# A change to a kernel

A Trainium2 kernel in raw Bass. Each change is traced through the code before it is run; then its result is given, and at the end why.

## The inputs

From the reference program:

~~~python
D_MODEL = 1024
BATCH = 1
SEQ = 1024
DEPTH = 1
SB_HEADS = 8
SB_HEAD_DIM = 64
SB_WIDTH = SB_HEADS * SB_HEAD_DIM
SB_QBLOCK = 128
DN_HEADS = 8
DN_KEY_DIM = 64
DN_VAL_DIM = 128
DN_QK_WIDTH = DN_HEADS * DN_KEY_DIM
DN_V_WIDTH = DN_HEADS * DN_VAL_DIM
DN_CONV_CH = 2 * DN_QK_WIDTH + DN_V_WIDTH
DN_CONV_WIDTH = 4
DN_CHUNK = 64
D_FF = 2816
FFN_CONV_WIDTH = 3
NORM_EPS = 1e-6
L2_EPS = 1e-6
IN_SIZES = (3 * SB_WIDTH, DN_CONV_CH, DN_V_WIDTH, DN_HEADS, DN_HEADS, 2 * D_MODEL)
IN_WIDTH = int(sum(IN_SIZES))
IN_SPLITS = tuple(int(s) for s in np.cumsum(IN_SIZES)[:-1])
kernel_name = "hybrid_stickbreak_gdn_convffn_block"
_drawn_inputs = setup_inputs
def setup_inputs(seed: int = 0) -> dict:
    key = jax.random.key(seed)
    ks = jax.random.split(key, 24)
    f32 = jnp.float32
    nrm = lambda k, shape, fan_in: jax.random.normal(k, shape, f32) * (fan_in ** -0.5)
    gain = lambda k, shape: 1.0 + 0.02 * jax.random.normal(k, shape, f32)
    x = jax.random.normal(ks[0], (BATCH, SEQ, D_MODEL), f32)
    c = jax.random.normal(ks[1], (BATCH, D_MODEL), f32)
    w_ada = nrm(ks[2], (DEPTH, D_MODEL, 6 * D_MODEL), D_MODEL)
    b_ada = 0.02 * jax.random.normal(ks[3], (DEPTH, 6 * D_MODEL), f32)
    norm1_w = gain(ks[4], (DEPTH, D_MODEL))
    w_in = nrm(ks[5], (DEPTH, D_MODEL, IN_WIDTH), D_MODEL)
    dn_conv_w = nrm(ks[6], (DEPTH, DN_CONV_WIDTH, DN_CONV_CH), DN_CONV_WIDTH)
    dn_A_log = jnp.log(jax.random.uniform(ks[7], (DEPTH, DN_HEADS), f32, 1.0, 16.0))
    dt = jnp.exp(jax.random.uniform(ks[8], (DEPTH, DN_HEADS), f32, jnp.log(0.001), jnp.log(0.1)))
    dn_dt_bias = dt + jnp.log(-jnp.expm1(-dt))
    dn_norm_w = gain(ks[9], (DEPTH, DN_VAL_DIM))
    w_proj_sb = nrm(ks[10], (DEPTH, SB_WIDTH, D_MODEL), SB_WIDTH)
    w_proj_dn = nrm(ks[11], (DEPTH, DN_V_WIDTH, D_MODEL), DN_V_WIDTH)
    w_out = nrm(ks[12], (DEPTH, D_MODEL, D_MODEL), D_MODEL)
    norm2_w = gain(ks[13], (DEPTH, D_MODEL))
    w_ffn_in = nrm(ks[14], (DEPTH, D_MODEL, 2 * D_FF), D_MODEL)
    ffn_conv_w = nrm(ks[15], (DEPTH, FFN_CONV_WIDTH, 2 * D_FF), FFN_CONV_WIDTH)
    ffn_conv_b = 0.02 * jax.random.normal(ks[16], (DEPTH, 2 * D_FF), f32)
    w_ffn_out = nrm(ks[17], (DEPTH, D_FF, D_MODEL), D_FF)
    final_norm_w = gain(ks[18], (D_MODEL,))
    return {"x": x, "c": c, "w_ada": w_ada, "b_ada": b_ada, "norm1_w": norm1_w, "w_in": w_in,
            "dn_conv_w": dn_conv_w, "dn_A_log": dn_A_log, "dn_dt_bias": dn_dt_bias,
            "dn_norm_w": dn_norm_w, "w_proj_sb": w_proj_sb, "w_proj_dn": w_proj_dn, "w_out": w_out,
            "norm2_w": norm2_w, "w_ffn_in": w_ffn_in, "ffn_conv_w": ffn_conv_w,
            "ffn_conv_b": ffn_conv_b, "w_ffn_out": w_ffn_out, "final_norm_w": final_norm_w}
def setup_inputs(seed=0):
    import zlib
    import numpy as np
    out = dict(_drawn_inputs(seed))
    spreads = {}
    factors = {'norm1_w': 4.805,
     'dn_norm_w': 8.0,
     'norm2_w': 12.351,
     'ffn_conv_b': 15.165,
     'final_norm_w': 8.489}
    for name, (base, spread) in spreads.items():
        noise = np.random.default_rng([zlib.crc32(name.encode()), seed]).standard_normal(out[name].shape)
        drawn = base * np.exp(spread * noise) if base else spread * noise
        out[name] = __import__('jax').numpy.asarray(drawn.astype(out[name].dtype))
    for name, factor in factors.items():
        out[name] = (out[name] * factor).astype(out[name].dtype)
    return out
~~~

## The kernel

This version passes the check below. Parts that the changes do not touch are left out, as marked.

~~~python
import concourse.bass as bass
from concourse import mybir
from contextlib import ExitStack
F32 = mybir.dt.float32
F32R = mybir.dt.float32r
BF16 = mybir.dt.bfloat16
ALU = mybir.AluOpType
ACT = mybir.ActivationFunctionType
AX = mybir.AxisListType
P = 128
D = 1024
S = 1024
KD = D // P
HALF = 512
EPS = 1e-6
HEADS = 8
N_PROJ = 53
B_DN, B_Z, B_SB, B_GATE = 1, 17, 25, 37
W_EXTRA = 4
BLK = KD * P + W_EXTRA
D_FF = 2816
KF = D_FF // P
NEG = -1e30
C_IDENT, C_ONES, C_ONES64, C_INCL, C_STRICT, C_SEL = 0, 128, 256, 384, 512, 640
# ... lines 25 to 28 left out
def three(hi_w, lo_w, hi_x, lo_x):
    return ((hi_w, hi_x), (hi_w, lo_x), (lo_w, hi_x))
def as_f32(ap):
    return ap.bitcast(F32)
class Scope:
    def __init__(self, nc, name, side="left"):
        self.nc, self.name, self.side, self.stack = nc, name, side, ExitStack()
        self.signals = []
    def sb(self, name, shape, dt=F32):
        return self.stack.enter_context(self.nc.sbuf_tensor(f"{self.name}_{name}", shape, dt, side=self.side))
    def ps(self, name, shape, dt=F32):
        return self.stack.enter_context(self.nc.psum_tensor(f"{self.name}_ps_{name}", shape, dt))
    def sem(self, name):
        signal = self.stack.enter_context(self.nc.semaphore(f"{self.name}_{name}"))
        self.signals.append(signal)
        return signal
    def sems(self, name, n):
        return [self.sem(f"{name}{i}") for i in range(n)]
    def close(self):
        self.stack.close()
        for signal in self.signals:
            self.nc.sync.sem_clear(signal)
def project_a(nc, g, d):
    ph = Scope(nc, "pa")
    PIECE = 4
    xT = ph.sb("xT", [P, KD, S])
    wa, acc = ph.sb("wa", [P, 2, PIECE, D]), ph.sb("acc", [P, 2, D])
    sq, std, rstd = ph.sb("sq", [P, 2, S]), ph.sb("std", [P, S]), ph.sb("rstd", [P, S])
    hf = ph.sb("hf", [P, 2, S])
    c_in = ph.sb("c_in", [P, KD])
    raw = ph.sb("raw", [P, 2, BLK])
    w_hi = ph.sb("w_hi", [P, 2, KD, P], F32R)
    w_lo = ph.sb("w_lo", [P, 2, KD, P], F32R)
    taps = ph.sb("taps", [P, 2, W_EXTRA])
    stage = ph.sb("stage", [P, 2, S])
    ps = [ph.ps(f"s{i}", [P, S]) for i in range(2)]
    ps_ss, ps_mod = ph.ps("ss", [P, S]), ph.ps("mod", [P, 3 * KD])
    ld_small, ld_c, ld_x, ld_a = ph.sem("ld_small"), ph.sem("ld_c"), ph.sems("ld_x", KD), ph.sems("ld_a", 2)
    ld, st = ph.sems("ld", 2), ph.sems("st", 2)
    c_done, acc_free, acc_done, eps_set = (ph.sem(n) for n in ("c_done", "acc_free", "acc_done", "eps_set"))
    sq_done, ss_done, std_done, rstd_done = (ph.sem(n) for n in ("sq_done", "ss_done", "std_done", "rstd_done"))
    mod_done, step, xn_done = (ph.sem(n) for n in ("mod_done", "step", "xn_done"))
    act_h, dve_h, hh_done, hl_done = (ph.sem(n) for n in ("act_h", "dve_h", "hh_done", "hl_done"))
    hi_done, lo_done, mm_done, out_done = (ph.sem(n) for n in ("hi_done", "lo_done", "mm_done", "out_done"))
    scaled, conv = ph.sem("scaled"), ph.sem("conv")
    block = ph.stack.enter_context(nc.Block())
# ... lines 75 to 84 left out
        def block_io(j, s, load=True):
# ... lines 86 to 117 left out
        def split(j, s):
            n = 2 * j + s
            act.wait_ge(ld[s], 16 * (j + 1))
            if not (isinstance(n, int) and n < 2):
                act.wait_ge(mm_done, n - 1)
            act.activation(w_hi[:, s], raw[:, s, 0:KD * P].rearrange("p (k m) -> p k m", k=KD), ACT.Copy)\
               .then_inc(hi_done, 1)
# ... lines 125 to 166 left out
        def low(j, s):
            n = 2 * j + s
            pool.wait_ge(hi_done, n + 1)
            if not (isinstance(n, int) and n < 2):
                pool.wait_ge(out_done, n - 1)
            pool.tensor_tensor(w_lo[:, s], raw[:, s, 0:KD * P].rearrange("p (k m) -> p k m", k=KD),
                               as_f32(w_hi[:, s]), ALU.subtract)
            pool.tensor_copy(taps[:, s], raw[:, s, KD * P:BLK]).then_inc(lo_done, 1)
# ... lines 175 to 247 left out
        def product(n, s, first=False):
            pe.wait_ge(lo_done, n + 1)
            if not first:
                pe.wait_ge(out_done, n - 1)
            for k in range(KD):
                if isinstance(n, int) and n == 0:
                    pe.wait_ge(hl_done, k + 1)
                hi, lo = w_hi[:, s, k], w_lo[:, s, k]
                for i, (w, x) in enumerate(three(hi, lo, g.h_hi[:, k], g.h_lo[:, k])):
                    for t in range(2):
                        mm = pe.matmul(ps[s][:, t * HALF:(t + 1) * HALF], w, x[:, t * HALF:(t + 1) * HALF],
                                       start=k == 0 and i == 0, stop=k == KD - 1 and i == 2)
            mm.then_inc(mm_done, 1)
# ... lines 261 to 284 left out
def stick(nc, g, d):
    ph = Scope(nc, "stick")
    PAIRS, TILES, UNITS = HEADS // 2, S // P, 16
# ... lines 288 to 302 left out
    ld_qk, ld_v, st = ph.sem("ld_qk"), ph.sem("ld_v"), ph.sems("st", 2)
    setup, high_done, low_done, bf_done = (ph.sem(n) for n in ("setup", "high_done", "low_done", "bf_done"))
    z_done, rest_done, beta_done, scan_done, w_done = (ph.sem(n) for n in ("z_done", "rest_done", "beta_done", "scan_done", "w_done"))
    t_done, hi_done, lo_done, av_done, o_done = (ph.sem(n) for n in ("t_done", "hi_done", "lo_done", "av_done", "o_done"))
    block = ph.stack.enter_context(nc.Block())
# ... lines 308 to 329 left out
        def load(p):
            for raw, b in ((q_raw, B_SB + p), (k_raw, B_SB + PAIRS + p)):
                for h in range(2):
                    for copy in range(2):
                        sp.dma_start(raw[copy * 64:copy * 64 + 64, h], d["proj"][b][h * 64:h * 64 + 64]).then_inc(ld_qk, 16)
            sp.dma_start(v_raw[:], d["proj"][B_SB + 2 * PAIRS + p]).then_inc(ld_v, 16)
# ... lines 336 to 409 left out
    def _(pool):
        pool.memset(as_f32(v_hi[:, 0]), 0.0).then_inc(setup, 1)
        pool.memset(as_f32(v_lo[:, 0]), 0.0).then_inc(setup, 1)
        pool.memset(rest[:, :, S:S + 1], 1.0).then_inc(setup, 1)
        for n in range(ALL):
            s, o = n % SLOTS, start(n)
            pool.wait_ge(beta_done, n + 1)
            pool.wait_ge(scan_done, n + 1)
            if n < 1:
                pool.wait_ge(setup, 3)
            pool.tensor_tensor(beta[:, s, o:S], beta[:, s, o:S], rest[:, s, o + 1:S + 1], ALU.mult)\
                .then_inc(w_done, 1)
            if n == 0:
                pool.memset(as_f32(v_hi[:, 1]), 0.0).then_inc(setup, 1)
            if n == 1:
                pool.memset(as_f32(v_lo[:, 1]), 0.0).then_inc(setup, 1)
# ... lines 426 to 449 left out
        def low(n):
            h, t0 = where(n)[1], n % 4 * P
            for no, j0, w in group_tiles(n):
                dve.wait_ge(hi_done, no + 1)
                dve.tensor_tensor(a_lo[:, h, j0:j0 + w, t0:t0 + P], ps_t[no % 2][:, 0:w],
                                  as_f32(a_hi[:, h, j0:j0 + w, t0:t0 + P]), ALU.subtract).then_inc(lo_done, 1)
# ... lines 456 to 534 left out
TILES = S // P
# ... lines 536 to 542 left out
        for _, (n, q) in zip(range(count), ticks):
# ... lines 544 to 636 left out
def project_b(nc, g, d):
    ph = Scope(nc, "pb")
# ... lines 639 to 641 left out
    raw = ph.sb("raw", [P, 2, KD * P])
    w_hi = ph.sb("w_hi", [P, 2, KD, P], F32R)
    w_lo = ph.sb("w_lo", [P, 2, KD, P], F32R)
    stage = ph.sb("stage", [P, 2, HALF])
    ps = [ph.ps(f"s{i}", [P, HALF]) for i in range(2)]
    ld, st = ph.sems("ld", 2), ph.sems("st", 2)
    hi_done, lo_done, mm_done, out_done = (ph.sem(n) for n in ("hi_done", "lo_done", "mm_done", "out_done"))
# ... lines 649 to 655 left out
    def area(first, pattern=None, count=1, **dims):
        cols = arena[:, int(first * S):int((first + count) * S)]
# ... lines 658 to 662 left out
    XR, RING = 4, 4
    x = area(0, "p (s n) -> p s n", count=XR, s=XR)
    sq = area(4, "p (s n) -> p s n", count=2, s=2)
# ... lines 666 to 671 left out
    part, part_late = area(20), area(21)
# ... lines 673 to 685 left out
    ss, std, rstd = ph.sb("ss", [P, HEADS]), ph.sb("std", [P, HEADS]), ph.sb("rstd", [P, HEADS])
# ... lines 687 to 695 left out
    ld_x, st_r = ph.sems("ld_x", XR), ph.sems("st_r", RING)
    sq_done, ss_done, norm_done, rn_done, n_done = (ph.sem(n) for n in ("sq_done", "ss_done", "norm_done", "rn_done", "n_done"))
    bc_done, kt_done, vt_done, b_used, c_used, ring_full = (
        ph.sem(n) for n in ("bc_done", "kt_done", "vt_done", "b_used", "c_used", "ring_full"))
    gu_done, diff_done, exp_done, mask_done, prod_done, tile_done = (
        ph.sem(n) for n in ("gu_done", "diff_done", "exp_done", "mask_done", "prod_done", "tile_done"))
# ... lines 702 to 706 left out
    o_done, o_copied, sum_done, std_done, rstd_done, on_done = (
        ph.sem(n) for n in ("o_done", "o_copied", "sum_done", "std_done", "rstd_done", "on_done"))
    block = ph.stack.enter_context(nc.Block())
# ... lines 710 to 771 left out
        for dst, src in ((rows["b"], ab[0:HEADS]), (rows["a"], ab[HEADS:2 * HEADS]),
                         (beta_sys[:], ab[0:HEADS].rearrange("h (c i) -> (h c) i", i=CHUNK)), (rows["reset"], d["reset"])):
# ... lines 774 to 842 left out
        def split(n):
            act.wait_ge(ld[n % 2], 16 * (n // 2 + 1))
            if n >= 2:
                act.wait_ge(mm_done, 2 * (n - 1))
            act.activation(w_hi[:, n % 2], raw[:, n % 2].rearrange("p (k m) -> p k m", k=KD), ACT.Copy)\
               .then_inc(hi_done, 1)
# ... lines 849 to 942 left out
        def low(n):
            pool.wait_ge(hi_done, n + 1)
            pool.tensor_tensor(w_lo[:, n % 2], raw[:, n % 2].rearrange("p (k m) -> p k m", k=KD),
                               as_f32(w_hi[:, n % 2]), ALU.subtract).then_inc(lo_done, 1)
# ... lines 947 to 1168 left out
    def _(pe):
# ... lines 1170 to 1183 left out
        for kind, *index in ORDER:
# ... lines 1185 to 1244 left out
            elif kind == "weights":
# ... lines 1246 to 1251 left out
                cols = slice(t * P, (t + 1) * P)
# ... lines 1253 to 1310 left out
            elif kind == "write":
                n, = index
                t, c = n // 2, n % 2
                frm = slice(c * CHUNK, (c + 1) * CHUNK)
                pe.wait_ge(vn_done, n + 1)
                for h in range(HEADS):
                    half = slice(h % 2 * DK, h % 2 * DK + DK)
# ... lines 1318 to 1323 left out
                                       start=False, stop=True, skip_group_check=True)
                    mm.then_inc(o_done, 1)
    ph.close()
def merge(nc, g, d):
    ph = Scope(nc, "merge")
    KA, KB = HEADS // 2, KD
# ... lines 1330 to 1340 stand in the diff
    @block.sync
    def _(sp):
        def load_w(m):
            if m >= 2:
                sp.wait_ge(lo_done, m - 1)
            sp.dma_start(raw[:, m % 2], d["w_merge"][m]).then_inc(ld[m % 2], 16)
        def load_gates(m):
            if m >= 2:
                sp.wait_ge(out_done, m - 1)
            for i in range(2):
# ... lines 1351 to 1360 stand in the diff
        for m in range(2, KD):
            load_w(m)
            load_gates(m)
    @block.scalar
    def _(act):
        def split(m):
            act.wait_ge(ld[m % 2], 16 * (m // 2 + 1))
            if m >= 2:
                act.wait_ge(mm_done, m - 1)
# ... lines 1370 to 1377 stand in the diff
    def _(pool):
        def low(m):
            pool.wait_ge(hi_done, m + 1)
            pool.tensor_tensor(w_lo[:, m % 2].rearrange("p k n -> p (k n)"), raw[:, m % 2],
                               as_f32(w_hi[:, m % 2].rearrange("p k n -> p (k n)")), ALU.subtract).then_inc(lo_done, 1)
        low(0)
# ... lines 1384 to 1399 stand in the diff
            for i in range(2):
                gate = gates[:, m % 2, i]
                dve.tensor_tensor(gate, ps[m % 2][i][:], gate, ALU.mult).then_inc(part_done, 1)
    @block.tensor
    def _(pe):
        for m in range(KD):
            s = m % 2
            pe.wait_ge(lo_done, m + 1)
            if m >= 2:
                pe.wait_ge(part_done, 2 * (m - 1))
            for k in range(K):
                if m == 0:
                    pe.wait_ge(ol_done, k + 1)
                branch, first, last = (0, 0, KA - 1) if k < KA else (1, KA, K - 1)
                for i, (w, x) in enumerate(three(w_hi[:, s, k], w_lo[:, s, k], o_hi[:, k], o_lo[:, k])):
                    for t in range(2):
                        cols = slice(t * HALF, (t + 1) * HALF)
                        mm = pe.matmul(ps[s][branch][:, cols], w, x[:, cols], start=k == first and i == 0,
# ... lines 1418 to 1556 stand in the diff
            act.wait_ge(ld[s], 16 * j + 16)
            if not first:
                act.wait_ge(mm_done, 2 * j + s - 1)
            act.activation(w_hi[:, s], raw[:, s, 0:KD * P].rearrange("p (k m) -> p k m", k=KD), ACT.Copy)\
               .then_inc(hi_done, 1)
# ... lines 1562 to 1634 stand in the diff
    MB = 4
    W = MB * P
    raw = ph.sb("raw", [P, 2, W])
    w_hi, w_lo = ph.sb("w_hi", [P, 2, W], F32R), ph.sb("w_lo", [P, 2, W], F32R)
    y_hi, y_lo = ph.sb("y_hi", [P, 2, S], F32R), ph.sb("y_lo", [P, 2, S], F32R)
    x3 = ph.sb("x3", [P, KD, S])
    sq, total, rstd = ph.sb("sq", [P, S]), ph.sb("total", [P, S]), ph.sb("rstd", [P, S])
    ps = [ph.ps(f"m{m}", [P, S]) for m in range(MB)]
    ld, ld_x, st = ph.sems("ld", 2), ph.sem("ld_x"), ph.sem("st")
    wh_done, wl_done, yh_done, yl_done, mm_done, last_done, x3_done = (
        ph.sem(n) for n in ("wh_done", "wl_done", "yh_done", "yl_done", "mm_done", "last_done", "x3_done"))
# ... lines 1646 to 1652 stand in the diff
        def load(n, s):
            src = w[n] if isinstance(n, int) else w[bass.ds(n, 1)].rearrange("o p n -> p (o n)")
            sp.dma_start(raw[:, s], src).then_inc(ld[s], 16)
        load(0, 0)
        load(1, 1)
        sp.dma_start(x3[:], d["x2"].rearrange("m p n -> p m n")).then_inc(ld_x, 16)
        with sp.Fori(0, KF - 1) as j:
            for s in range(2):
                sp.wait_ge(wl_done, 2 * j + s + 1)
                load(2 * j + s + 2, s)
        for m in range(KD):
            sp.wait_ge(out_done, m + 1)
            sp.dma_start(d["out"][m], x3[:, m]).then_inc(st, 16)
# ... lines 1666 to 1692 stand in the diff
        act.activation(sq[:], ps[0][:], ACT.Sqrt, scale=1.0 / D, bias=g.eps[:]).then_inc(std_done, 1)
    @block.gpsimd
    def _(pool):
        pool.memset(total[:], 0.0).then_inc(add_done, 1)
        with pool.Fori(0, KF) as j:
            for s in range(2):
                pool.wait_ge(wh_done, 2 * j + s + 1)
                pool.tensor_tensor(w_lo[:, s], raw[:, s], as_f32(w_hi[:, s]), ALU.subtract).then_inc(wl_done, 1)
        for m in range(KD):
            pool.wait_ge(sq_done, m + 1)
            pool.wait_ge(add_done, m + 1)
# ... lines 1704 to 1712 stand in the diff
                n = grp * MB + m
                dve.wait_ge(last_done, n + 1)
                if n == 0:
# ... lines 1716 to 1730 stand in the diff
        dve.wait_ge(rstd_done, 1)
        for m in range(KD):
            dve.scalar_tensor_tensor(x3[:, m], x3[:, m], g.small["norms"][:, 2 * KD + m:2 * KD + m + 1], rstd[:],
                                     ALU.mult, ALU.mult).then_inc(out_done, 1)
    @block.tensor
    def _(pe):
        def step(n, s, grp, first=False, last=False):
            pe.wait_ge(wl_done, n + 1)
            pe.wait_ge(yl_done, n + 1)
            for m in range(MB):
                if first and grp:
                    pe.wait_ge(x3_done, m + 1)
                cut = slice(m * P, (m + 1) * P)
                for i, (w, x) in enumerate(three(w_hi[:, s, cut], w_lo[:, s, cut], y_hi[:, s], y_lo[:, s])):
                    for t in range(2):
                        cols = slice(t * HALF, (t + 1) * HALF)
                        mm = pe.matmul(ps[m][:, cols], w, x[:, cols], start=first and i == 0, stop=last and i == 2)
# ... lines 1748 to 1761 left out
        for t in range(2):
            cols = slice(t * HALF, (t + 1) * HALF)
# ... lines 1764 to 1775 left out
def build(nc, d):
    with ExitStack() as stack:
        sb = lambda name, shape, dt=F32: stack.enter_context(nc.sbuf_tensor(name, shape, dt))
        g = Shared()
        g.const = sb("const", [P, C_RESET])
        g.eps = sb("eps", [P, 1])
        g.c_act = sb("c_act", [P, KD])
        g.mod = sb("mod", [P, 6 * KD])
        g.small = {"b_ada": sb("b_ada", [P, 6 * KD]), "norms": sb("norms", [P, 3 * KD]),
                   "dn_norm": sb("dn_norm", [P, 1]), "dn_head": sb("dn_head", [HEADS, 2])}
        def hidden(scope, n):
            g.h_hi = scope.sb(f"{n}_hi", [P, KD, S], F32R)
            g.h_lo = scope.sb(f"{n}_lo", [P, KD, S], F32R)
        scope = Scope(nc, "h1")
        hidden(scope, "h1")
        project_a(nc, g, d)
# ... lines 1792 to 1807 stand in the diff
def constants():
    import numpy as np
    t = np.zeros((P, C_END), np.float32)
    i, j = np.arange(P)[:, None], np.arange(P)[None]
    chunk = i // 64 == j // 64
    t[:, C_IDENT:C_IDENT + P] = i == j
    t[:, C_ONES:C_ONES + P] = 1
# ... lines 1815 to 1824 left out
def kernel(x, c, w_ada, b_ada, norm1_w, w_in, dn_conv_w, dn_A_log, dn_dt_bias, dn_norm_w,
# ... lines 1826 to 1832 left out
    def blocks(w, cols, extra=None, pad=0):
        out = []
        for b, c0 in enumerate(cols):
            part = w[:, c0:c0 + P].reshape(-1, P, P).transpose(1, 0, 2).reshape(P, -1)
# ... lines 1837 to 1839 left out
    sb, ab = 12 * P, 36 * P
    cols = [ab] + [sb + b * P for b in range(24)] + [b * P for b in range(12)] + [ab + 16 + b * P for b in range(16)]
    conv = np.asarray(dn_conv_w)[0].T.reshape(16, P, W_EXTRA)
# ... lines 1843 to 1877 left out
~~~

## The check

Each version is built for the chip and then run in the instruction-level simulator with its race detector on. The run must end, and the outputs must be finite and agree with the reference within bounds. A version can fail by a data race, a semaphore race, a deadlock, NaN or inf, wrong values, a read of memory that it has not written, or a refusal by the build. The simulator fills memory that was never written with NaN and refuses most reads of bytes that still belong to an earlier tile.

## Change 1, to the kernel above

~~~diff
--- before.py
+++ after.py
@@ -1330,11 +1330,12 @@
     K = KA + KB
     raw = ph.sb("raw", [P, 2, K * P])
     w_hi, w_lo = ph.sb("w_hi", [P, 2, K, P], F32R), ph.sb("w_lo", [P, 2, K, P], F32R)
-    o_raw = ph.sb("o_raw", [P, 2, S])
+    OR = 4
+    o_raw = ph.sb("o_raw", [P, OR, S])
     o_hi, o_lo = ph.sb("o_hi", [P, K, S], F32R), ph.sb("o_lo", [P, K, S], F32R)
     gates = ph.sb("gates", [P, 2, 2, S])
     ps = [[ph.ps(f"s{s}_{i}", [P, S]) for i in range(2)] for s in range(2)]
-    ld, ld_g, ld_o = ph.sems("ld", 2), ph.sems("ld_g", 2), ph.sems("ld_o", 2)
+    ld, ld_g, ld_o = ph.sems("ld", 2), ph.sems("ld_g", 2), ph.sems("ld_o", OR)
     oh_done, ol_done, hi_done, lo_done, mm_done, part_done, out_done = (
         ph.sem(n) for n in ("oh_done", "ol_done", "hi_done", "lo_done", "mm_done", "part_done", "out_done"))
     block = ph.stack.enter_context(nc.Block())
@@ -1351,10 +1352,10 @@
                 sp.dma_start(gates[:, m % 2, i], d["proj"][B_GATE + i * KD + m]).then_inc(ld_g[m % 2], 16)
         load_w(0)
         for k in range(K):
-            if k >= 2:
-                sp.wait_ge(ol_done, k - 1)
+            if k >= OR:
+                sp.wait_ge(ol_done, k - OR + 1)
             src = d["o_a"][k] if k < KA else d["o_b"][k - KA]
-            sp.dma_start(o_raw[:, k % 2], src).then_inc(ld_o[k % 2], 16)
+            sp.dma_start(o_raw[:, k % OR], src).then_inc(ld_o[k % OR], 16)
         load_w(1)
         load_gates(0)
         load_gates(1)
@@ -1370,8 +1371,8 @@
             act.activation(w_hi[:, m % 2].rearrange("p k n -> p (k n)"), raw[:, m % 2], ACT.Copy).then_inc(hi_done, 1)
         split(0)
         for k in range(K):
-            act.wait_ge(ld_o[k % 2], 16 * (k // 2 + 1))
-            act.activation(o_hi[:, k], o_raw[:, k % 2], ACT.Copy).then_inc(oh_done, 1)
+            act.wait_ge(ld_o[k % OR], 16 * (k // OR + 1))
+            act.activation(o_hi[:, k], o_raw[:, k % OR], ACT.Copy).then_inc(oh_done, 1)
         for m in range(1, KD):
             split(m)
     @block.gpsimd
@@ -1384,16 +1385,16 @@
         for m in range(1, KD):
             low(m)
             pool.wait_ge(part_done, 2 * m)
-            pool.tensor_tensor(g.merged[:, m - 1], gates[:, (m - 1) % 2, 0], gates[:, (m - 1) % 2, 1], ALU.add)\
+            pool.tensor_tensor(g.y_a[:, m - 1], gates[:, (m - 1) % 2, 0], gates[:, (m - 1) % 2, 1], ALU.add)\
                 .then_inc(out_done, 1)
         pool.wait_ge(part_done, 2 * KD)
-        pool.tensor_tensor(g.merged[:, KD - 1], gates[:, (KD - 1) % 2, 0], gates[:, (KD - 1) % 2, 1], ALU.add)\
+        pool.tensor_tensor(g.y_a[:, KD - 1], gates[:, (KD - 1) % 2, 0], gates[:, (KD - 1) % 2, 1], ALU.add)\
             .then_inc(out_done, 1)
     @block.vector
     def _(dve):
         for k in range(K):
             dve.wait_ge(oh_done, k + 1)
-            dve.tensor_tensor(o_lo[:, k], o_raw[:, k % 2], as_f32(o_hi[:, k]), ALU.subtract).then_inc(ol_done, 1)
+            dve.tensor_tensor(o_lo[:, k], o_raw[:, k % OR], as_f32(o_hi[:, k]), ALU.subtract).then_inc(ol_done, 1)
         for m in range(KD):
             dve.wait_ge(mm_done, m + 1)
             dve.wait_ge(ld_g[m % 2], 32 * (m // 2 + 1))
@@ -1418,139 +1419,51 @@
                                        stop=k == last and i == 2)
             mm.then_inc(mm_done, 1)
     ph.close()
-def output(nc, g, d):
-    ph = Scope(nc, "out")
-    raw = ph.sb("raw", [P, 2, KD * P])
-    w_hi, w_lo = ph.sb("w_hi", [P, 2, KD, P], F32R), ph.sb("w_lo", [P, 2, KD, P], F32R)
-    hi, lo = g.h_hi, g.h_lo
-    x2 = ph.sb("x2", [P, KD, S])
-    sq, total = ph.sb("sq", [P, S]), ph.sb("total", [P, S])
-    hf = ph.sb("hf", [P, 2, S])
-    ps = [ph.ps(f"s{s}", [P, S]) for s in range(2)]
-    ps_ss = ph.ps("ss", [P, S])
-    ld, ld_x, st = ph.sems("ld", 2), ph.sems("ld_x", KD), ph.sem("st")
-    mh_done, ml_done, hi_done, lo_done, mm_done, x2_done = (
-        ph.sem(n) for n in ("mh_done", "ml_done", "hi_done", "lo_done", "mm_done", "x2_done"))
-    sq_done, add_done, ss_done, std_done, rstd_done = (
-        ph.sem(n) for n in ("sq_done", "add_done", "ss_done", "std_done", "rstd_done"))
-    xn_done, h_done, hh_done, hl_done = (ph.sem(n) for n in ("xn_done", "h_done", "hh_done", "hl_done"))
-    block = ph.stack.enter_context(nc.Block())
-    @block.sync
-    def _(sp):
-        for m in range(KD):
-            if m >= 2:
-                sp.wait_ge(lo_done, m - 1)
-            sp.dma_start(raw[:, m % 2], d["w_out"][m]).then_inc(ld[m % 2], 16)
-            sp.dma_start(x2[:, m], d["xT"][m]).then_inc(ld_x[m], 16)
-        for m in range(KD):
-            sp.wait_ge(x2_done, m + 1)
-            sp.dma_start(d["x2"][m], x2[:, m]).then_inc(st, 16)
-        sp.wait_ge(st, 16 * KD)
-    @block.scalar
-    def _(act):
-        def split(m):
-            act.wait_ge(ld[m % 2], 16 * (m // 2 + 1))
-            if m >= 2:
-                act.wait_ge(mm_done, m - 1)
-            act.activation(w_hi[:, m % 2].rearrange("p k n -> p (k n)"), raw[:, m % 2], ACT.Copy).then_inc(hi_done, 1)
-        split(0)
-        for k in range(KD):
-            act.activation(hi[:, k], g.merged[:, k], ACT.Copy).then_inc(mh_done, 1)
-        for m in range(KD):
-            if m + 1 < KD:
-                split(m + 1)
-            act.wait_ge(x2_done, m + 1)
-            if m:
-                act.wait_ge(add_done, m + 1)
-            act.activation(sq[:], x2[:, m], ACT.Square).then_inc(sq_done, 1)
-        act.wait_ge(ss_done, 1)
-        act.activation(sq[:], ps_ss[:], ACT.Sqrt, scale=1.0 / D, bias=g.eps[:]).then_inc(std_done, 1)
-        for k in range(KD):
-            act.wait_ge(xn_done, k + 1)
-            if k >= 2:
-                act.wait_ge(hl_done, k - 1)
-            act.activation(hf[:, k % 2], hf[:, k % 2], ACT.Identity, scale=g.mod[:, 4 * KD + k:4 * KD + k + 1],
-                           bias=g.mod[:, 3 * KD + k:3 * KD + k + 1]).then_inc(h_done, 1)
-            act.wait_ge(h_done, k + 1)
-            act.activation(g.h_hi[:, k], hf[:, k % 2], ACT.Copy).then_inc(hh_done, 1)
-    @block.gpsimd
-    def _(pool):
-        def low(m):
-            pool.wait_ge(hi_done, m + 1)
-            pool.tensor_tensor(w_lo[:, m % 2].rearrange("p k n -> p (k n)"), raw[:, m % 2],
-                               as_f32(w_hi[:, m % 2].rearrange("p k n -> p (k n)")), ALU.subtract).then_inc(lo_done, 1)
-        pool.memset(total[:], 0.0).then_inc(add_done, 1)
-        low(0)
-        for m in range(KD):
-            if m + 1 < KD:
-                low(m + 1)
-            pool.wait_ge(sq_done, m + 1)
-            pool.wait_ge(add_done, m + 1)
-            pool.tensor_tensor(total[:], total[:], sq[:], ALU.add).then_inc(add_done, 1)
-        pool.wait_ge(rstd_done, 1)
-        for k in range(KD):
-            if k >= 2:
-                pool.wait_ge(hl_done, k - 1)
-            pool.tensor_tensor(hf[:, k % 2], x2[:, k], total[:], ALU.mult).then_inc(xn_done, 1)
-    @block.vector
-    def _(dve):
-        for k in range(KD):
-            dve.wait_ge(mh_done, k + 1)
-            dve.tensor_tensor(lo[:, k], g.merged[:, k], as_f32(hi[:, k]), ALU.subtract).then_inc(ml_done, 1)
-        for m in range(KD):
-            dve.wait_ge(mm_done, m + 1)
-            dve.wait_ge(ld_x[m], 16)
-            dve.scalar_tensor_tensor(x2[:, m], ps[m % 2][:], g.mod[:, 2 * KD + m:2 * KD + m + 1], x2[:, m],
-                                     ALU.mult, ALU.add).then_inc(x2_done, 1)
-        dve.wait_ge(std_done, 1)
-        dve.reciprocal(total[:], sq[:]).then_inc(rstd_done, 1)
-        for k in range(KD):
-            dve.wait_ge(hh_done, k + 1)
-            dve.tensor_tensor(g.h_lo[:, k], hf[:, k % 2], as_f32(g.h_hi[:, k]), ALU.subtract).then_inc(hl_done, 1)
-    @block.tensor
-    def _(pe):
-        for m in range(KD):
-            s = m % 2
-            pe.wait_ge(lo_done, m + 1)
-            if m >= 2:
-                pe.wait_ge(x2_done, m - 1)
-            for k in range(KD):
-                if m == 0:
-                    pe.wait_ge(ml_done, k + 1)
-                for i, (w, x) in enumerate(three(w_hi[:, s, k], w_lo[:, s, k], hi[:, k], lo[:, k])):
-                    for t in range(2):
-                        cols = slice(t * HALF, (t + 1) * HALF)
-                        mm = pe.matmul(ps[s][:, cols], w, x[:, cols], start=k == 0 and i == 0,
-                                       stop=k == KD - 1 and i == 2)
-            mm.then_inc(mm_done, 1)
-        pe.wait_ge(add_done, KD + 1)
-        for t in range(2):
-            cols = slice(t * HALF, (t + 1) * HALF)
-            mm = pe.matmul(ps_ss[:, cols], g.const[:, C_ONES:C_ONES + P], total[:, cols], start=True, stop=True)
-        mm.then_inc(ss_done, 1)
-    ph.close()
-def ffn_up(nc, g, d):
+def output_and_up(nc, g, d):
     ph = Scope(nc, "up")
     raw = ph.sb("raw", [P, 2, BLK])
     w_hi, w_lo = ph.sb("w_hi", [P, 2, KD, P], F32R), ph.sb("w_lo", [P, 2, KD, P], F32R)
     taps = ph.sb("taps", [P, 2, W_EXTRA])
     u = ph.sb("u", [P, 2, S])
+    hi, lo = g.h_hi, g.h_lo
+    merged = g.y_a
+    x2, xn = g.y_b[:, 0:KD], g.y_b[:, KD:KD + 3]
+    sq, total = g.y_b[:, KD + 3], g.y_b[:, KD + 4]
     ps = [ph.ps(f"s{s}", [P, S]) for s in range(2)]
-    ld = ph.sems("ld", 2)
+    ps_ss = ph.ps("ss", [P, S])
+    ld, ld_x, st = ph.sems("ld", 2), ph.sems("ld_x", KD), ph.sem("st")
+    mh_done, ml_done, x2_done, scaled_x = (ph.sem(n) for n in ("mh_done", "ml_done", "x2_done", "scaled_x"))
+    sq_done, add_done, ss_done, std_done, rstd_done = (
+        ph.sem(n) for n in ("sq_done", "add_done", "ss_done", "std_done", "rstd_done"))
+    xn_pool, xn_dve, hh_done, hl_done = (ph.sem(n) for n in ("xn_pool", "xn_dve", "hh_done", "hl_done"))
     hi_done, lo_done, mm_done, scaled, conv, gate_done, y_done = (
         ph.sem(n) for n in ("hi_done", "lo_done", "mm_done", "scaled", "conv", "gate_done", "y_done"))
     block = ph.stack.enter_context(nc.Block())
+    J0, J1 = KD // 2, KD // 2 + KF
+    ON_DVE = (0, 3, 6)
+    def normalised(k):
+        return (xn_dve, ON_DVE.index(k) + 1) if k in ON_DVE else (xn_pool, k - sum(j < k for j in ON_DVE) + 1)
     @block.sync
     def _(sp):
         def load(n, s):
-            src = d["w_up"][n] if isinstance(n, int) else d["w_up"][bass.ds(n, 1)].rearrange("o p n -> p (o n)")
+            src = d["w_up"][n - KD] if isinstance(n, int) else d["w_up"][bass.ds(n - KD, 1)].rearrange("o p n -> p (o n)")
             sp.dma_start(raw[:, s], src).then_inc(ld[s], 16)
-        load(0, 0)
-        load(1, 1)
-        with sp.Fori(0, KF - 1) as j:
+        for m in range(KD):
+            if m >= 2:
+                sp.wait_ge(lo_done, m - 1)
+            sp.dma_start(raw[:, m % 2, 0:KD * P], d["w_out"][m]).then_inc(ld[m % 2], 16)
+            sp.dma_start(x2[:, m], d["xT"][m]).then_inc(ld_x[m], 16)
+        for s in range(2):
+            sp.wait_ge(lo_done, KD - 1 + s)
+            load(KD + s, s)
+        for m in range(KD):
+            sp.wait_ge(x2_done, m + 1)
+            sp.dma_start(d["x2"][m], x2[:, m]).then_inc(st, 16)
+        with sp.Fori(J0, J1 - 1) as j:
             for s in range(2):
                 sp.wait_ge(lo_done, 2 * j + s + 1)
                 load(2 * j + s + 2, s)
+        sp.wait_ge(st, 16 * KD)
     @block.scalar
     def _(act):
         def split(j, s, first=False):
@@ -1562,73 +1475,161 @@
         def scale(j, s, first=False):
             act.wait_ge(mm_done, 2 * j + s + 1)
             if not first:
-                act.wait_ge(y_done, j)
+                act.wait_ge(y_done, j - J0)
             act.activation(u[:, s], ps[s][:], ACT.Identity, scale=taps[:, s, 2:3], bias=taps[:, s, 3:4])\
                .then_inc(scaled, 1)
         def silu(j):
-            act.wait_ge(conv, 4 * j + 2)
+            act.wait_ge(conv, 4 * (j - J0) + 2)
             act.activation(u[:, 0], u[:, 0], ACT.Silu).then_inc(gate_done, 1)
         split(0, 0, True)
-        split(0, 1, True)
-        scale(0, 0, True)
-        split(1, 0)
-        silu(0)
-        scale(0, 1, True)
-        with act.Fori(1, KF - 1) as j:
+        for k in range(KD):
+            act.activation(hi[:, k], merged[:, k], ACT.Copy).then_inc(mh_done, 1)
+        for m in range(KD):
+            if m + 1 < KD:
+                split((m + 1) // 2, (m + 1) % 2, m == 0)
+            act.wait_ge(x2_done, m + 1)
+            if m:
+                act.wait_ge(add_done, m + 1)
+            act.activation(sq, x2[:, m], ACT.Square).then_inc(sq_done, 1)
+        split(J0, 0)
+        act.wait_ge(ss_done, 1)
+        act.activation(sq, ps_ss[:], ACT.Sqrt, scale=1.0 / D, bias=g.eps[:]).then_inc(std_done, 1)
+        act.wait_ge(st, 16 * KD)
+        for k in range(KD):
+            act.activation(x2[:, k], x2[:, k], ACT.Copy, scale=g.mod[:, 4 * KD + k:4 * KD + k + 1]).then_inc(scaled_x, 1)
+            if k == KD - 1:
+                split(J0, 1)
+            if k >= 3:
+                high_h2 = k - 3
+                act.wait_ge(*normalised(high_h2))
+                act.activation(hi[:, high_h2], xn[:, high_h2 % 3], ACT.Identity, bias=g.mod[:, 3 * KD + high_h2:3 * KD + high_h2 + 1])\
+                   .then_inc(hh_done, 1)
+        for k in range(KD - 3, KD):
+            act.wait_ge(*normalised(k))
+            act.activation(hi[:, k], xn[:, k % 3], ACT.Identity, bias=g.mod[:, 3 * KD + k:3 * KD + k + 1])\
+               .then_inc(hh_done, 1)
+        scale(J0, 0, True)
+        split(J0 + 1, 0)
+        silu(J0)
+        scale(J0, 1, True)
+        with act.Fori(J0 + 1, J1 - 1) as j:
             split(j, 1)
             scale(j, 0)
             split(j + 1, 0)
             silu(j)
             scale(j, 1)
-        split(KF - 1, 1)
-        scale(KF - 1, 0)
-        silu(KF - 1)
-        scale(KF - 1, 1)
+        split(J1 - 1, 1)
+        scale(J1 - 1, 0)
+        silu(J1 - 1)
+        scale(J1 - 1, 1)
     @block.gpsimd
     def _(pool):
-        def low(j, s, first=False):
-            pool.wait_ge(hi_done, 2 * j + s + 1)
-            if not first:
-                pool.wait_ge(conv, 4 * (j - 1) + 2 * s + 2)
+        def low(j, s):
             pool.tensor_tensor(w_lo[:, s], raw[:, s, 0:KD * P].rearrange("p (k m) -> p k m", k=KD),
                                as_f32(w_hi[:, s]), ALU.subtract)
             pool.tensor_copy(taps[:, s], raw[:, s, KD * P:BLK]).then_inc(lo_done, 1)
-        low(0, 0, True)
-        low(0, 1, True)
-        with pool.Fori(1, KF) as j:
-            low(j, 0)
-            low(j, 1)
+        def low_out(m):
+            pool.wait_ge(hi_done, m + 1)
+            pool.tensor_tensor(w_lo[:, m % 2], raw[:, m % 2, 0:KD * P].rearrange("p (k m) -> p k m", k=KD),
+                               as_f32(w_hi[:, m % 2]), ALU.subtract).then_inc(lo_done, 1)
+        pool.memset(total, 0.0).then_inc(add_done, 1)
+        low_out(0)
+        for m in range(KD):
+            if m + 1 < KD:
+                low_out(m + 1)
+            if m < KD - 1:
+                pool.wait_ge(sq_done, m + 1)
+                pool.wait_ge(add_done, m + 1)
+                pool.tensor_tensor(total, total, sq, ALU.add).then_inc(add_done, 1)
+        pool.wait_ge(hi_done, KD + 1)
+        low(J0, 0)
+        pool.wait_ge(rstd_done, 1)
+        for k in range(KD):
+            if k in ON_DVE:
+                continue
+            if k >= 3:
+                pool.wait_ge(hl_done, k - 2)
+            pool.wait_ge(scaled_x, k + 1)
+            pool.tensor_tensor(xn[:, k % 3], x2[:, k], total, ALU.mult).then_inc(xn_pool, 1)
+        pool.wait_ge(hi_done, KD + 2)
+        low(J0, 1)
+        with pool.Fori(J0 + 1, J1) as j:
+            for s in range(2):
+                pool.wait_ge(hi_done, 2 * j + s + 1)
+                pool.wait_ge(conv, 4 * (j - J0 - 1) + 2 * s + 2)
+                low(j, s)
     @block.vector
     def _(dve):
-        with dve.Fori(0, KF) as j:
+        for k in range(KD):
+            dve.wait_ge(mh_done, k + 1)
+            dve.tensor_tensor(lo[:, k], merged[:, k], as_f32(hi[:, k]), ALU.subtract).then_inc(ml_done, 1)
+        for m in range(KD):
+            dve.wait_ge(mm_done, m + 1)
+            dve.wait_ge(ld_x[m], 16)
+            dve.scalar_tensor_tensor(x2[:, m], ps[m % 2][:], g.mod[:, 2 * KD + m:2 * KD + m + 1], x2[:, m],
+                                     ALU.mult, ALU.add).then_inc(x2_done, 1)
+        dve.wait_ge(std_done, 1)
+        dve.reciprocal(total, sq).then_inc(rstd_done, 1)
+        dve.wait_ge(rstd_done, 1)
+        def normalise(k):
+            if k >= 3:
+                dve.wait_ge(hl_done, k - 2)
+            dve.wait_ge(scaled_x, k + 1)
+            dve.tensor_tensor(xn[:, k % 3], x2[:, k], total, ALU.mult).then_inc(xn_dve, 1)
+        normalise(0)
+        for k in range(KD):
+            dve.wait_ge(hh_done, k + 1)
+            dve.scalar_tensor_tensor(lo[:, k], xn[:, k % 3], g.mod[:, 3 * KD + k:3 * KD + k + 1], as_f32(hi[:, k]),
+                                     ALU.add, ALU.subtract).then_inc(hl_done, 1)
+            if k + 3 in ON_DVE:
+                normalise(k + 3)
+        def gated(j, y):
             for s in range(2):
-                dve.wait_ge(scaled, 2 * j + s + 1)
+                dve.wait_ge(scaled, 2 * (j - J0) + s + 1)
                 for back in (1, 2):
                     if back == 2:
-                        dve.wait_ge(conv, 4 * j + 2 * s + 1)
+                        dve.wait_ge(conv, 4 * (j - J0) + 2 * s + 1)
                     dve.scalar_tensor_tensor(u[:, s, back:S], ps[s][:, 0:S - back], taps[:, s, 2 - back:3 - back],
                                              u[:, s, back:S], ALU.mult, ALU.add).then_inc(conv, 1)
-            dve.wait_ge(conv, 4 * j + 4)
-            dve.wait_ge(gate_done, j + 1)
-            dve.tensor_tensor(g.y[:, bass.ds(j, 1)], u[:, 0:1], u[:, 1:2], ALU.mult).then_inc(y_done, 1)
+            dve.wait_ge(conv, 4 * (j - J0) + 4)
+            dve.wait_ge(gate_done, j - J0 + 1)
+            dve.tensor_tensor(y, u[:, 0:1], u[:, 1:2], ALU.mult).then_inc(y_done, 1)
+        with dve.Fori(J0, J0 + KD) as j:
+            gated(j, g.y_a[:, bass.ds(j - J0, 1)])
+        with dve.Fori(J0 + KD, J1) as j:
+            gated(j, g.y_b[:, bass.ds(j - (J0 + KD), 1)])
     @block.tensor
     def _(pe):
-        def product(j, s, first=False):
-            pe.wait_ge(lo_done, 2 * j + s + 1)
-            if not first:
-                pe.wait_ge(conv, 4 * (j - 1) + 2 * s + 2)
+        def product(n, s, ready=None):
             for k in range(KD):
+                if ready is not None:
+                    pe.wait_ge(ready, k + 1)
                 for i, (w, x) in enumerate(three(w_hi[:, s, k], w_lo[:, s, k], g.h_hi[:, k], g.h_lo[:, k])):
                     for t in range(2):
                         cols = slice(t * HALF, (t + 1) * HALF)
                         mm = pe.matmul(ps[s][:, cols], w, x[:, cols], start=k == 0 and i == 0,
                                        stop=k == KD - 1 and i == 2)
             mm.then_inc(mm_done, 1)
-        product(0, 0, True)
-        product(0, 1, True)
-        with pe.Fori(1, KF) as j:
-            product(j, 0)
-            product(j, 1)
+        for m in range(KD):
+            pe.wait_ge(lo_done, m + 1)
+            if m >= 2:
+                pe.wait_ge(x2_done, m - 1)
+            product(m, m % 2, ml_done if m == 0 else None)
+        for i, (part, ready) in enumerate(((total, add_done), (sq, sq_done))):
+            pe.wait_ge(ready, KD)
+            for t in range(2):
+                cols = slice(t * HALF, (t + 1) * HALF)
+                mm = pe.matmul(ps_ss[:, cols], g.const[:, C_ONES:C_ONES + P], part[:, cols], start=i == 0, stop=i == 1)
+        mm.then_inc(ss_done, 1)
+        for s in range(2):
+            pe.wait_ge(lo_done, KD + s + 1)
+            pe.wait_ge(x2_done, KD - 1 + s)
+            product(KD + s, s, hl_done if s == 0 else None)
+        with pe.Fori(J0 + 1, J1) as j:
+            for s in range(2):
+                pe.wait_ge(lo_done, 2 * j + s + 1)
+                pe.wait_ge(conv, 4 * (j - J0 - 1) + 2 * s + 2)
+                product(2 * j + s, s)
     ph.close()
 def ffn_down(nc, g, d):
     ph = Scope(nc, "down")
@@ -1646,7 +1647,7 @@
     sq_done, add_done, ss_done, std_done, rstd_done, out_done = (
         ph.sem(n) for n in ("sq_done", "add_done", "ss_done", "std_done", "rstd_done", "out_done"))
     block = ph.stack.enter_context(nc.Block())
-    STEPS = 2 * KF
+    parts = ((0, KD // 2, g.y_a, 0), (KD // 2, KF // 2, g.y_b, KD))
     @block.sync
     def _(sp):
         w = d["w_down"].rearrange("g k p n -> (g k) p n")
@@ -1666,27 +1667,29 @@
         sp.wait_ge(st, 16 * KD)
     @block.scalar
     def _(act):
-        def split(n, s, y_n, read=None):
+        def split(n, s, y, read=None):
             act.wait_ge(ld[s], 8 * (n - s) + 16)
             if read:
                 act.wait_ge(*read)
             act.activation(w_hi[:, s], raw[:, s], ACT.Copy).then_inc(wh_done, 1)
-            act.activation(y_hi[:, s:s + 1], g.y[:, bass.ds(y_n, 1)], ACT.Copy).then_inc(yh_done, 1)
+            act.activation(y_hi[:, s:s + 1], y, ACT.Copy).then_inc(yh_done, 1)
         def square(m):
             act.wait_ge(x3_done, m + 1)
             if m:
                 act.wait_ge(add_done, m + 1)
             act.activation(sq[:], x3[:, m], ACT.Square).then_inc(sq_done, 1)
-        split(0, 0, 0)
-        split(1, 1, 1)
-        with act.Fori(1, KF // 2) as j:
-            for s in range(2):
-                split(2 * j + s, s, 2 * j + s, (mm_done, 2 * j + s - 1))
-        split(KF, 0, 0, (mm_done, KF - 1))
-        split(KF + 1, 1, 1, (last_done, MB))
-        with act.Fori(KF // 2 + 1, KF) as j:
-            for s in range(2):
-                split(2 * j + s, s, 2 * j + s - KF, (mm_done, 2 * j + s - 2))
+        split(0, 0, g.y_a[:, 0:1])
+        split(1, 1, g.y_a[:, 1:2])
+        for first, end, y, y0 in parts:
+            with act.Fori(max(first, 1), end) as j:
+                for s in range(2):
+                    split(2 * j + s, s, y[:, bass.ds(2 * j + s - y0, 1)], (mm_done, 2 * j + s - 1))
+        split(KF, 0, g.y_a[:, 0:1], (mm_done, KF - 1))
+        split(KF + 1, 1, g.y_a[:, 1:2], (last_done, MB))
+        for first, end, y, y0 in parts:
+            with act.Fori(KF // 2 + max(first, 1), KF // 2 + end) as j:
+                for s in range(2):
+                    split(2 * j + s, s, y[:, bass.ds(2 * j + s - KF - y0, 1)], (mm_done, 2 * j + s - 2))
         for m in range(KD):
             square(m)
         act.wait_ge(ss_done, 1)
@@ -1704,9 +1707,9 @@
             pool.tensor_tensor(total[:], total[:], sq[:], ALU.add).then_inc(add_done, 1)
     @block.vector
     def _(dve):
-        def low(n, s, y_n):
+        def low(n, s, y):
             dve.wait_ge(yh_done, n + 1)
-            dve.tensor_tensor(y_lo[:, s:s + 1], g.y[:, bass.ds(y_n, 1)], as_f32(y_hi[:, s:s + 1]), ALU.subtract)\
+            dve.tensor_tensor(y_lo[:, s:s + 1], y, as_f32(y_hi[:, s:s + 1]), ALU.subtract)\
                .then_inc(yl_done, 1)
         def residual(grp):
             for m in range(MB):
@@ -1716,15 +1719,17 @@
                     dve.wait_ge(ld_x, 16)
                 dve.scalar_tensor_tensor(x3[:, n], ps[m][:], g.mod[:, 5 * KD + n:5 * KD + n + 1], x3[:, n],
                                          ALU.mult, ALU.add).then_inc(x3_done, 1)
-        with dve.Fori(0, KF // 2) as j:
-            for s in range(2):
-                low(2 * j + s, s, 2 * j + s)
-        low(KF, 0, 0)
+        for first, end, y, y0 in parts:
+            with dve.Fori(first, end) as j:
+                for s in range(2):
+                    low(2 * j + s, s, y[:, bass.ds(2 * j + s - y0, 1)])
+        low(KF, 0, g.y_a[:, 0:1])
         residual(0)
-        low(KF + 1, 1, 1)
-        with dve.Fori(KF // 2 + 1, KF) as j:
-            for s in range(2):
-                low(2 * j + s, s, 2 * j + s - KF)
+        low(KF + 1, 1, g.y_a[:, 1:2])
+        for first, end, y, y0 in parts:
+            with dve.Fori(KF // 2 + max(first, 1), KF // 2 + end) as j:
+                for s in range(2):
+                    low(2 * j + s, s, y[:, bass.ds(2 * j + s - KF - y0, 1)])
         residual(1)
         dve.wait_ge(std_done, 1)
         dve.reciprocal(rstd[:], sq[:]).then_inc(rstd_done, 1)
@@ -1792,16 +1797,13 @@
         project_b(nc, g, d)
         scope.close()
         stick(nc, g, d)
-        merged = Scope(nc, "merged")
-        g.merged = merged.sb("merged", [P, KD, S])
+        mlp = Scope(nc, "mlp")
+        g.y_a = mlp.sb("y_a", [P, KD, S])
         merge(nc, g, d)
+        g.y_b = mlp.sb("y_b", [P, KF - KD, S])
         h2 = Scope(nc, "h2", side="right")
         hidden(h2, "h2")
-        output(nc, g, d)
-        merged.close()
-        mlp = Scope(nc, "mlp")
-        g.y = mlp.sb("y", [P, KF, S])
-        ffn_up(nc, g, d)
+        output_and_up(nc, g, d)
         h2.close()
         ffn_down(nc, g, d)
         mlp.close()
~~~

### Trace

1. Hunks in order.
- merge: `o_raw` goes from 2 to 4 slots and `ld_o` to 4 semaphores. The `ol_done` and `ld_o` counts are rewritten with `OR`. The result goes to `g.y_a` instead of `g.merged`.
- `output` and `ffn_up` become `output_and_up`. One weight stream n = 0..51 shares `raw`, `w_hi`, `w_lo`, `ps`, `ld`, `hi_done`, `lo_done` and `mm_done`. `x2`, `xn`, `sq` and `total` are views of `g.y_b`, and `merged` is `g.y_a`. `ps_ss` gets two accumulating terms. Normalisation is split between pool and dve.
- ffn_down: `STEPS` is removed, and y is read through `parts` from `y_a` or `y_b`.
- build: `y_a` is allocated before merge, `y_b` after it.

2. Merge ring. For k=4 the wait is `ol_done` >= 1, meaning the dve read of k=0 is finished, and it followed `oh_done` of k=0. For k=11 it is 8, the reader of k=7, also slot 3. `ld_o[k % OR]` expects 16*(k//4+1): 16 for k=0..3, 48 for k=8..11. Each slot has one load in flight, so the counts are unambiguous.

3. Space in merge. raw 12288, w_hi and w_lo 12288 each, o_raw 16384, o_hi and o_lo 49152 each, gates 16384: 167936 bytes. With y_a at 32768 the sum is 200704. The trn2 budget is about 208 KiB (212992) once the descriptor scratch is taken out, as the Trainium skill's SBUF page gives it. That leaves 12288 for the globals. Apart from `const` they are about 530 bytes. `C_RESET` lies in left-out lines; const would need over 2900 columns to overflow. project_a already holds about 196704 beside the same globals. No overflow can be shown.
   In output_and_up: y_a+y_b 90112, h2 65536, own buffers 32832, about 188480. PSUM: two `ps` and `ps_ss`, two banks each, six of eight.

4. Views of `y_b`, which has KF-KD = 14 slots: x2 0..7, xn 8..10, sq 11, total 12. All are in range and disjoint. Each is written before it is read: x2 by DMA, total by memset, sq by Square, xn by the multiplications.

5. Weight stream. ACT split n=2 waits `ld[0]` 32 and `mm_done` 1; n=8 (j=4) waits `ld[0]` 80 and `mm_done` 7; n=9 waits `ld[1]` 80 and `mm_done` 8. Slot 0 gets four w_out loads and then load(8), the fifth: 80. load(8) waits `lo_done` 7 (m=6 read, same slot) and load(9) waits 8. Pool writes `w_lo` after `hi_done` n+1, which carries the `mm_done` wait. In the SP loop j=4, s=0 waits `lo_done` 9 and loads w_up[2]; the last trip j=24, s=1 loads n=51, w_up[43] of 44. The new `low` has no wait of its own, but both direct calls have `hi_done` KD+1 or KD+2 in front, and the loop has its two waits.

6. Sum of squares. Pool adds only for m<7, so `add_done` ends at 8. Do any waits want 9? ACT square m=7 waits `add_done` 8, and PE waits KD = 8 and `sq_done` 8. All are reachable. `total` holds m=0..6 and `sq` holds m=7; PE sums both, with start at i=0 and stop at i=1 per bank, the t halves being different banks. Sqrt then overwrites `sq` after `ss_done`, and reciprocal overwrites `total` after `std_done`, so PE has finished with both.

7. In-place scaling of x2. The stores to d["x2"] read x2 while ACT would overwrite it. `act.wait_ge(st, 16 * KD)` requires all eight stores, 128, so the full count has arrived. Can SP reach those stores? It first needs `lo_done` 8 and then `x2_done` 8, neither of which depends on the scaling. Its Fori wait for `lo_done` 9 is served by low(J0,0), fed by split(J0,0), which precedes the ACT wait. No cycle there. `ACT.Copy` takes a [P,1] scale here; the activation page gives scale as an immediate or a per-partition pointer, though it notes special operand handling for Copy. Nothing on the page refuses it.

8. Normalisation trips. dve has k=0,3,6 (slot 0), pool has 1,2,4,5,7 (slots 1,2,1,2,1). `normalised` gives dve counts 1,2,3 and pool counts 1,2,3,4,5 (k=4: 4-2+1=3; k=7: 7-3+1=5), matching issue order.
   ACT k=0..2 only scale. k=3 raises `scaled_x` to 4 and waits `xn_dve` 1, which needed `scaled_x` 1. hi0 gives `hh_done` 1; dve lo0 gives `hl_done` 1; normalise(3) wants `hl_done` 1 and `scaled_x` 4, both there.
   ACT k=6 raises 7 before waiting for normalised(3); dve normalise(6) at k=3 wants `hl_done` 4 and `scaled_x` 7. Pool k=7 wants `hl_done` 5 and `scaled_x` 8, the latter raised before ACT's split(J0,1). That split needs `mm_done` 8 and load(9), both earlier. The chain finishes.
   Slot reuse: `hl_done` k-2 means lo of k-3 is done, and that follows the hi read of the same slot.

9. Is the value unchanged? Formerly (x2*rstd)*scale+bias; now (x2*scale)*rstd, with bias added in the Identity and again in `ALU.add, ALU.subtract`. So lo = (xn+b)-hi. The algebra agrees to rounding.

10. Overwriting `h_hi` and `h_lo`, which fed the w_out products. ACT's first write follows `ss_done`, from matmuls issued after every product; PE matmuls complete in program order. dve writes lo after `hh_done`. Product(8) waits `hl_done` k+1 for each k, and product(9) follows it. `ps[0]` needs `x2_done` 7 (m=6) and `ps[1]` 8: correct readers.

11. FFN counts. scale(J0,0) waits `mm_done` 9, product n=8. `conv` restarts at 0, so j-J0 appears in every conv, scaled, gate and y count; `lo_done`, `hi_done` and `mm_done` run on and use j. Pool j=5, s=0 waits `hi_done` 11 and `conv` 2. At j=25, s=1, conv 84 of 88 is asked. ACT j=5 scale waits `y_done` 1. split(5,0) wants `ld[0]` 96, the sixth load. Last split(25,1) wants `ld[1]` 416, the 26th.

12. gated writes y over merged and later over x2, xn, sq and total. merged's readers are ACT (before `mh_done`, seen by dve) and dve itself. The pool reads of x2 and total precede `xn_pool`, then hi, then `hh_done`, which dve waits for. Indices are y_a 0..7 for j=4..11 and y_b 0..13 for j=12..25.

13. ffn_down. Part two: j=4 gives y_b 0, j=10, s=1 gives 13. Second pass: j=12 gives y_a 2, j=14, s=1 gives 7, j=15 gives y_b 0, j=21, s=1 gives 13. Semaphore counts depend on n alone and n still runs contiguously. `STEPS` has no use in the printed lines; the tail of that function is left out.

14. Weighing. No deadlock, uncovered reuse or wrong count turned up. The riskiest new access is the in-place scaling of x2 beside its outgoing stores, closed by `act.wait_ge(st, 16 * KD)`. Residual doubt lies with the pointer scale on Copy, the unseen const width and unseen lines. The forecast is a pass.

Verdict before the run: it passes the check (chance of passing: 83 in 100).

### Result

The version passed the check.

## Why change 1 passed

A near version read memory that it had not written, or went out of bounds:

~~~text
RuntimeError: Attempt to read data for sbuf tensor mlp_y_y (id: 70) accessed memory that's potentially conflicting with
  - mlp_y (line 38, 
~~~

From that version to this one (the hunks that bear on the fault; 7 others are left out):

~~~diff
--- before.py
+++ after.py
@@ -1386,8 +1386,8 @@
             low(m)
             pool.wait_ge(part_done, 2 * m)
-            pool.tensor_tensor(g.y[:, m - 1], gates[:, (m - 1) % 2, 0], gates[:, (m - 1) % 2, 1], ALU.add)\
+            pool.tensor_tensor(g.y_a[:, m - 1], gates[:, (m - 1) % 2, 0], gates[:, (m - 1) % 2, 1], ALU.add)\
                 .then_inc(out_done, 1)
         pool.wait_ge(part_done, 2 * KD)
-        pool.tensor_tensor(g.y[:, KD - 1], gates[:, (KD - 1) % 2, 0], gates[:, (KD - 1) % 2, 1], ALU.add)\
+        pool.tensor_tensor(g.y_a[:, KD - 1], gates[:, (KD - 1) % 2, 0], gates[:, (KD - 1) % 2, 1], ALU.add)\
             .then_inc(out_done, 1)
     @block.vector
@@ -1427,7 +1427,7 @@
     u = ph.sb("u", [P, 2, S])
     hi, lo = g.h_hi, g.h_lo
-    merged = g.y[:, 0:KD]
-    x2, xn = g.y[:, KD:2 * KD], g.y[:, 2 * KD:2 * KD + 3]
-    sq, total = g.y[:, 2 * KD + 3], g.y[:, 2 * KD + 4]
+    merged = g.y_a
+    x2, xn = g.y_b[:, 0:KD], g.y_b[:, KD:KD + 3]
+    sq, total = g.y_b[:, KD + 3], g.y_b[:, KD + 4]
     ps = [ph.ps(f"s{s}", [P, S]) for s in range(2)]
     ps_ss = ph.ps("ss", [P, S])
@@ -1791,9 +1799,7 @@
         stick(nc, g, d)
         mlp = Scope(nc, "mlp")
-        g.y = mlp.sb("y", [P, KD, S])
+        g.y_a = mlp.sb("y_a", [P, KD, S])
         merge(nc, g, d)
-        mlp.close()
-        mlp = Scope(nc, "mlp_y")
-        g.y = mlp.sb("y", [P, KF, S])
+        g.y_b = mlp.sb("y_b", [P, KF - KD, S])
         h2 = Scope(nc, "h2", side="right")
         hidden(h2, "h2")
~~~

The place that could most easily have broken is the handover of the merged rows from `merge` to `output_and_up`. `merge` writes them on Pool, and the next function reads them under its own name.

The passing version writes `g.y_a[:, m - 1]`, reads through `merged = g.y_a`, and allocates `y_a` once before `merge`. `y_a` stays open until `mlp.close()` after `ffn_down`. The extra 14 slots come as a separate tensor, `g.y_b = mlp.sb("y_b", [P, KF - KD, S])`.

The near version wrote the rows into an 8-slot `y` of scope `mlp` (printed as `mlp_y`). It then ran `mlp.close()` and opened a 22-slot `y` in scope `mlp_y` (printed as `mlp_y_y`), reading `merged = g.y[:, 0:KD]` from that. No printed line writes those rows under the new tensor before they are read. The run refused a read for `mlp_y_y` that conflicted with `mlp_y`. The message names the two tensors but no instruction; likely it is ACT's `act.activation(hi[:, k], merged[:, k], ACT.Copy)`.

The deciding rule comes from the check's text and the message: the simulator refuses most reads, through a later tensor, of bytes that still belong to an earlier one. Whether the old bytes would still be intact on a chip is not run.

The trace in hindsight. The forecast was right. The pass rests mainly on steps 5, 7, 8 and 10 to 12, whose recounts hold: `raw` load n=51, `st` 128, `hl_done` k - 2, `conv` 84 of 88.

The near version's risk was barely examined. Step 1 lists the facts: merge's result goes to `g.y_a`, `merged` is `g.y_a`, and "`y_a` is allocated before merge, `y_b` after it". Step 4 proves write before read for `y_b` alone. No step draws the conclusion that `y_a` stays open from merge's writes to the `merged` reads. Step 14 ranks the in-place scaling of `x2` as riskiest instead.

The result settles, for build and simulator, the pointer scale on `ACT.Copy`, the space with the unprinted width `C_RESET`, and the left-out end of `ffn_down` after `STEPS` went. It settles nothing about a chip.

To carry over. When a change grows a buffer between the function that fills it and the one that reads it, check that the reader uses the very tensor that was written and that it was not closed and reallocated in between. Here a second tensor beside the first kept the data valid.
